# Rescheduling of the modulation (ada) chunks across the mix phase, with extra PE warm-up matmuls and a delayed V-state store

A Trainium2 kernel in raw Bass, reviewed for correctness before it was run.

## The reference

~~~python
import math
import jax, jax.numpy as jnp
from jax import lax
import numpy as np
D_MODEL = 1024
BATCH = 1
SEQ = 256
DEPTH = 1
DEC_BATCH = 8
DEC_SEQ = 4
PAST_LEN = 256
PAGE_SIZE = 128
HEAD_DIM = 64
DSA_GROUPS = ((128, 1), (512, 4), (2048, 16))
DSA_HEADS = 4
DSA_BLOCK = 128
MOBA_HEADS = 4
MOBA_BLOCK = 256
MOBA_TOPK = 3
MOBA_Q_CHUNK = 64
ROT_DIM = HEAD_DIM // 4
ROPE_THETA = 500000.0
D_FF = -(-8 * D_MODEL // (3 * 256)) * 256
N_DSA_GROUPS = len(DSA_GROUPS)
DSA_WIDTH = N_DSA_GROUPS * DSA_HEADS * HEAD_DIM
DSA_OUT = DSA_HEADS * HEAD_DIM
MOBA_WIDTH = MOBA_HEADS * HEAD_DIM
W_IN_SPLITS = [DSA_WIDTH, 2 * DSA_WIDTH, 3 * DSA_WIDTH, 3 * DSA_WIDTH + MOBA_WIDTH,
               3 * DSA_WIDTH + 2 * MOBA_WIDTH, 3 * DSA_WIDTH + 3 * MOBA_WIDTH,
               3 * DSA_WIDTH + 3 * MOBA_WIDTH + D_MODEL]
W_IN_COLS = 3 * DSA_WIDTH + 3 * MOBA_WIDTH + 2 * D_MODEL
LN_EPS = 1e-5
ALPHA = (2 * DEPTH) ** 0.25
BETA = (8 * DEPTH) ** -0.25
kernel_name = "dilated_moba_gated_deepnorm_decoder_step"
def _rope(x, pos):
    inv = jnp.exp(-math.log(ROPE_THETA) * jnp.arange(0, ROT_DIM, 2, dtype=jnp.float32) / ROT_DIM)
    ang = pos.astype(jnp.float32)[:, None] * inv[None, :]
    cos, sin = jnp.cos(ang)[:, None, :], jnp.sin(ang)[:, None, :]
    xr = x[..., :ROT_DIM].astype(jnp.float32)
    x1, x2 = xr[..., :ROT_DIM // 2], xr[..., ROT_DIM // 2:]
    rot = jnp.concatenate([x1 * cos - x2 * sin, x2 * cos + x1 * sin], axis=-1).astype(x.dtype)
    return jnp.concatenate([rot, x[..., ROT_DIM:]], axis=-1)
def _layer_norm(x, g, b):
    xf = x.astype(jnp.float32)
    mu = xf.mean(-1, keepdims=True)
    var = jnp.square(xf - mu).mean(-1, keepdims=True)
    return ((xf - mu) * lax.rsqrt(var + LN_EPS)).astype(x.dtype) * g + b
def _softmax_lse(s):
    m = s.max(-1, keepdims=True)
    p = jnp.exp(s - m)
    den = p.sum(-1, keepdims=True)
    return p / den, (m + jnp.log(den))[..., 0]
def _dilated_prompt(q, k, v, dil, n_off):
    B, S, H, E = q.shape
    L = S // dil
    Lp = -(-L // DSA_BLOCK) * DSA_BLOCK
    nb = Lp // DSA_BLOCK
    def strided(x):
        x = x.reshape(B, L, dil, H, E).transpose(0, 2, 3, 1, 4)
        x = jnp.pad(x, ((0, 0), (0, 0), (0, 0), (0, Lp - L), (0, 0)))
        return x.reshape(B, dil, H, nb, DSA_BLOCK, E)
    def with_prev(x):
        prev = jnp.pad(x, ((0, 0), (0, 0), (0, 0), (1, 0), (0, 0), (0, 0)))[:, :, :, :-1]
        return jnp.concatenate([prev, x], axis=4)
    qb = strided(q)
    kk, vv = with_prev(strided(k)), with_prev(strided(v))
    s = jnp.einsum('bghnqe,bghnke->bghnqk', qb, kk).astype(jnp.float32) * (E ** -0.5)
    qi = jnp.arange(DSA_BLOCK)[:, None]
    kj = jnp.arange(2 * DSA_BLOCK)[None, :]
    off = DSA_BLOCK + qi - kj
    blk = jnp.arange(nb)[:, None, None]
    valid = (off >= 0) & (off <= n_off) & (blk * DSA_BLOCK + kj - DSA_BLOCK >= 0)
    p, lse = _softmax_lse(jnp.where(valid, s, -jnp.inf))
    o = jnp.einsum('bghnqk,bghnke->bghnqe', p.astype(v.dtype), vv)
    o = o.reshape(B, dil, H, Lp, E)[:, :, :, :L].transpose(0, 3, 1, 2, 4).reshape(B, S, H, E)
    lse = lse.reshape(B, dil, H, Lp)[:, :, :, :L].transpose(0, 3, 1, 2).reshape(B, S, H)
    return o, lse
def _dilated_sample(q, k, v, buf, dil, n_off):
    B, T, H, E = q.shape
    Lw = buf.shape[1]
    kv = jnp.concatenate([buf, jnp.stack([k, v], axis=2)], axis=1)
    idx = Lw + jnp.arange(T)[:, None] - dil * jnp.arange(n_off + 1)[None, :]
    ok = idx >= 0
    g = kv[:, jnp.maximum(idx, 0)]
    s = jnp.einsum('bthe,btjhe->bthj', q, g[:, :, :, 0]).astype(jnp.float32) * (E ** -0.5)
    p, lse = _softmax_lse(jnp.where(ok[None, :, None, :], s, -jnp.inf))
    o = jnp.einsum('bthj,btjhe->bthe', p.astype(v.dtype), g[:, :, :, 1])
    return o, lse, kv[:, T:]
def _merge_groups(outs, lses):
    w = jax.nn.softmax(jnp.stack(lses, axis=0), axis=0)
    o = jnp.einsum('gbsh,gbshe->bshe', w, jnp.stack(outs, axis=0).astype(jnp.float32))
    return o.astype(outs[0].dtype)
def _moba_blocks(k, v):
    B, L, H, E = k.shape
    Lp = -(-L // MOBA_BLOCK) * MOBA_BLOCK
    pad = ((0, 0), (0, Lp - L), (0, 0), (0, 0))
    to_blocks = lambda x: jnp.pad(x, pad).reshape(B, Lp // MOBA_BLOCK, MOBA_BLOCK, H, E).transpose(0, 3, 1, 2, 4)
    kblk, vblk = to_blocks(k), to_blocks(v)
    kmean = kblk.astype(jnp.float32).mean(axis=3).astype(k.dtype)
    return kblk, vblk, kmean
def _moba_core(q, q_pos, kblk, vblk, kmean):
    B, Q, H, E = q.shape
    NB = kblk.shape[2]
    topk = min(MOBA_TOPK, NB)
    scale = E ** -0.5
    qh = q.transpose(0, 2, 1, 3)
    own = q_pos // MOBA_BLOCK
    gate = jnp.einsum('bhqe,bhne->bhqn', qh, kmean).astype(jnp.float32)
    past = jnp.arange(NB)[None, :] < own[:, None]
    top_s, top_i = lax.top_k(jnp.where(past, gate, -jnp.inf), topk)
    sel_ok = jnp.isfinite(top_s)
    pick = jax.vmap(jax.vmap(lambda blocks, ix: blocks[ix]))
    k_sel, v_sel = pick(kblk, top_i), pick(vblk, top_i)
    k_own, v_own = jnp.take(kblk, own, axis=2), jnp.take(vblk, own, axis=2)
    s_sel = jnp.einsum('bhqe,bhqkle->bhqkl', qh, k_sel).astype(jnp.float32) * scale
    s_sel = jnp.where(sel_ok[..., None], s_sel, -jnp.inf).reshape(B, H, Q, topk * MOBA_BLOCK)
    key_pos = own[:, None] * MOBA_BLOCK + jnp.arange(MOBA_BLOCK)[None, :]
    s_own = jnp.einsum('bhqe,bhqle->bhql', qh, k_own).astype(jnp.float32) * scale
    s_own = jnp.where(key_pos <= q_pos[:, None], s_own, -jnp.inf)
    p = jax.nn.softmax(jnp.concatenate([s_sel, s_own], axis=-1), axis=-1).astype(vblk.dtype)
    p_sel = p[..., :topk * MOBA_BLOCK].reshape(B, H, Q, topk, MOBA_BLOCK)
    p_own = p[..., topk * MOBA_BLOCK:]
    o = (jnp.einsum('bhqkl,bhqkle->bhqe', p_sel, v_sel)
         + jnp.einsum('bhql,bhqle->bhqe', p_own, v_own))
    return o.transpose(0, 2, 1, 3)
def _moba_prompt(q, k, v, pos):
    B, S, H, E = q.shape
    kblk, vblk, kmean = _moba_blocks(k, v)
    n = S // MOBA_Q_CHUNK
    qc = q.reshape(B, n, MOBA_Q_CHUNK, H, E).transpose(1, 0, 2, 3, 4)
    pc = pos.reshape(n, MOBA_Q_CHUNK)
    o = lax.map(lambda a: _moba_core(a[0], a[1], kblk, vblk, kmean), (qc, pc))
    return o.transpose(1, 0, 2, 3, 4).reshape(B, S, H, E)
def _moba_sample(q, k, v, pool, page_table, pos):
    B, T, H, E = q.shape
    past = pool[page_table].reshape(B, page_table.shape[1] * pool.shape[1], 2, H, E)
    kv = jnp.concatenate([past, jnp.stack([k, v], axis=2)], axis=1)
    kblk, vblk, kmean = _moba_blocks(kv[:, :, 0], kv[:, :, 1])
    return _moba_core(q, pos, kblk, vblk, kmean)
def _prompt_mixer(qa, ka, va, qb, kb, vb, pos):
    S = qa.shape[1]
    outs, lses, new_state = [], [], []
    for g, (win, dil) in enumerate(DSA_GROUPS):
        hs = slice(g * DSA_HEADS, (g + 1) * DSA_HEADS)
        o, l = _dilated_prompt(qa[:, :, hs], ka[:, :, hs], va[:, :, hs], dil, win // dil)
        outs.append(o)
        lses.append(l)
        new_state.append(jnp.stack([ka[:, :, hs], va[:, :, hs]], axis=2)[:, S - min(win, S):])
    ob = _moba_prompt(qb, kb, vb, pos)
    new_state.append(jnp.stack([kb, vb], axis=2))
    return _merge_groups(outs, lses), ob, new_state
def _sample_mixer(qa, ka, va, qb, kb, vb, pos, bufs, pool, page_table):
    outs, lses, new_state = [], [], []
    for g, (win, dil) in enumerate(DSA_GROUPS):
        hs = slice(g * DSA_HEADS, (g + 1) * DSA_HEADS)
        o, l, nbuf = _dilated_sample(qa[:, :, hs], ka[:, :, hs], va[:, :, hs], bufs[g], dil, win // dil)
        outs.append(o)
        lses.append(l)
        new_state.append(nbuf)
    ob = _moba_sample(qb, kb, vb, pool, page_table, pos)
    new_state.append(jnp.stack([kb, vb], axis=2))
    return _merge_groups(outs, lses), ob, new_state
def _trunk_layer(x, c, pos, mixer, w_ada, b_ada, w_in, w_pa, w_pb, w_o,
                 ln1_g, ln1_b, w_up, w_down, ln2_g, ln2_b):
    B, S, _ = x.shape
    mod = (jax.nn.silu(c) @ w_ada + b_ada).reshape(B, 6, 1, D_MODEL)
    sh1, sc1, g1, sh2, sc2, g2 = [mod[:, i] for i in range(6)]
    h = x * (1 + sc1) + sh1
    qa, ka, va, qb, kb, vb, ga, gb = jnp.split(h @ w_in, W_IN_SPLITS, axis=-1)
    heads = lambda t: t.reshape(B, S, -1, HEAD_DIM)
    qa, ka, va = _rope(heads(qa), pos), _rope(heads(ka), pos), heads(va)
    qb, kb, vb = _rope(heads(qb), pos), _rope(heads(kb), pos), heads(vb)
    oa, ob, new_state = mixer(qa, ka, va, qb, kb, vb, pos)
    merged = (jax.nn.sigmoid(ga) * (oa.reshape(B, S, DSA_OUT) @ w_pa)
              + jax.nn.sigmoid(gb) * (ob.reshape(B, S, MOBA_WIDTH) @ w_pb))
    x = _layer_norm(ALPHA * x + g1 * (merged @ w_o), ln1_g, ln1_b)
    h2 = x * (1 + sc2) + sh2
    up, gt = jnp.split(h2 @ w_up, 2, axis=-1)
    f = (jax.nn.silu(gt) * up) @ w_down
    x = _layer_norm(ALPHA * x + g2 * f, ln2_g, ln2_b)
    return x, new_state
def setup_inputs(seed: int = 0) -> dict:
    key = jax.random.key(seed)
    ks = jax.random.split(key, 24)
    f32 = jnp.float32
    nrm = lambda k, shape, s: jax.random.normal(k, shape, f32) * s
    n_pages = PAST_LEN // PAGE_SIZE
    n_used = DEC_BATCH * n_pages
    n_phys = n_used + max(1, n_used // 4)
    page_table = jax.random.permutation(ks[0], n_phys)[:n_used].reshape(DEC_BATCH, n_pages).astype(jnp.int32)
    lw = [min(w, PAST_LEN) for w, _ in DSA_GROUPS]
    return {
        'x_prompt': nrm(ks[1], (BATCH, SEQ, D_MODEL), 1.0),
        'x_sample': nrm(ks[2], (DEC_BATCH, DEC_SEQ, D_MODEL), 1.0),
        'cache_kv_a0': nrm(ks[3], (DEPTH, DEC_BATCH, lw[0], 2, DSA_HEADS, HEAD_DIM), 1.0),
        'cache_kv_a1': nrm(ks[4], (DEPTH, DEC_BATCH, lw[1], 2, DSA_HEADS, HEAD_DIM), 1.0),
        'cache_kv_a2': nrm(ks[5], (DEPTH, DEC_BATCH, lw[2], 2, DSA_HEADS, HEAD_DIM), 1.0),
        'cache_kv_b': nrm(ks[6], (DEPTH, n_phys, PAGE_SIZE, 2, MOBA_HEADS, HEAD_DIM), 1.0),
        'page_table': page_table,
        'c_prompt': nrm(ks[7], (BATCH, D_MODEL), 1.0),
        'c_sample': nrm(ks[8], (DEC_BATCH, D_MODEL), 1.0),
        'w_ada': nrm(ks[9], (DEPTH, D_MODEL, 6 * D_MODEL), 0.5 * D_MODEL ** -0.5),
        'b_ada': nrm(ks[10], (DEPTH, 6 * D_MODEL), 0.02),
        'w_in': nrm(ks[11], (DEPTH, D_MODEL, W_IN_COLS), D_MODEL ** -0.5),
        'w_pa': nrm(ks[12], (DEPTH, DSA_OUT, D_MODEL), DSA_OUT ** -0.5),
        'w_pb': nrm(ks[13], (DEPTH, MOBA_WIDTH, D_MODEL), MOBA_WIDTH ** -0.5),
        'w_o': nrm(ks[14], (DEPTH, D_MODEL, D_MODEL), BETA * D_MODEL ** -0.5),
        'ln1_g': 1.0 + nrm(ks[15], (DEPTH, D_MODEL), 0.02),
        'ln1_b': nrm(ks[16], (DEPTH, D_MODEL), 0.02),
        'w_up': nrm(ks[17], (DEPTH, D_MODEL, 2 * D_FF), D_MODEL ** -0.5),
        'w_down': nrm(ks[18], (DEPTH, D_FF, D_MODEL), BETA * D_FF ** -0.5),
        'ln2_g': 1.0 + nrm(ks[19], (DEPTH, D_MODEL), 0.02),
        'ln2_b': nrm(ks[20], (DEPTH, D_MODEL), 0.02),
    }
def reference(x_prompt, x_sample, cache_kv_a0, cache_kv_a1, cache_kv_a2, cache_kv_b, page_table,
              c_prompt, c_sample, w_ada, b_ada, w_in, w_pa, w_pb, w_o, ln1_g, ln1_b,
              w_up, w_down, ln2_g, ln2_b):
    past_len = page_table.shape[1] * cache_kv_b.shape[2]
    pos_p = jnp.arange(x_prompt.shape[1], dtype=jnp.int32)
    pos_s = past_len + jnp.arange(x_sample.shape[1], dtype=jnp.int32)
    yp, ys = x_prompt, x_sample
    states_p, states_s = [], []
    for layer in range(DEPTH):
        lw = (w_ada[layer], b_ada[layer], w_in[layer], w_pa[layer], w_pb[layer], w_o[layer],
              ln1_g[layer], ln1_b[layer], w_up[layer], w_down[layer], ln2_g[layer], ln2_b[layer])
        yp, st_p = _trunk_layer(yp, c_prompt, pos_p, _prompt_mixer, *lw)
        bufs = (cache_kv_a0[layer], cache_kv_a1[layer], cache_kv_a2[layer])
        pool = cache_kv_b[layer]
        ys, st_s = _trunk_layer(
            ys, c_sample, pos_s,
            lambda qa, ka, va, qb, kb, vb, pos: _sample_mixer(qa, ka, va, qb, kb, vb, pos, bufs, pool, page_table),
            *lw)
        states_p.append(st_p)
        states_s.append(st_s)
    kv_a0_p, kv_a1_p, kv_a2_p, kv_b_p = [jnp.stack(s, axis=0) for s in zip(*states_p)]
    kv_a0_s, kv_a1_s, kv_a2_s, kv_b_s = [jnp.stack(s, axis=0) for s in zip(*states_s)]
    return (yp, ys, kv_a0_p, kv_a1_p, kv_a2_p, kv_b_p, kv_a0_s, kv_a1_s, kv_a2_s, kv_b_s)
_drawn_inputs = setup_inputs
def setup_inputs(seed=0):
    import zlib
    import numpy as np
    out = dict(_drawn_inputs(seed))
    spreads = {}
    factors = {'cache_kv_b': 6.395, 'ln1_g': 7.707, 'ln1_b': 7.771, 'ln2_g': 8.014, 'ln2_b': 8.339}
    for name, (base, spread) in spreads.items():
        noise = np.random.default_rng([zlib.crc32(name.encode()), seed]).standard_normal(out[name].shape)
        drawn = base * np.exp(spread * noise) if base else spread * noise
        out[name] = __import__('jax').numpy.asarray(drawn.astype(out[name].dtype))
    for name, factor in factors.items():
        out[name] = (out[name] * factor).astype(out[name].dtype)
    return out
~~~

## The kernel before

This version passed the check below.

Parts that the change does not touch are left out, as marked.

~~~python
import math
from contextlib import ExitStack
import concourse.bass as bass
from concourse import mybir
from concourse.alu_op_type import AluOpType as ALU
F32 = mybir.dt.float32
F32R = mybir.dt.float32r
ACT = mybir.ActivationFunctionType
D = 1024
KT = D // 128
PROMPT = 256
DEC_B, DEC_T = 8, 4
SAMPLE = DEC_B * DEC_T
TOK = PROMPT + SAMPLE
PAST = 256
PAGE = 128
N_PAGES = PAST // PAGE
E = 64
ROT = E // 4
THETA = 500000.0
D_FF = -(-8 * D // (3 * 256)) * 256
FT = D_FF // 128
WIN = (128, 512, 2048)
DIL = (1, 4, 16)
BUF = tuple(min(w, PAST) for w in WIN)
ALPHA = 2.0 ** 0.25
EPS = 1e-5
SCALE = E ** -0.5
NEG = -1.0e30
RAW = 3
SPLIT = 4
MIX_C = (0, 1, 2, 3, 4, 5, 9, 10, 11)
# ... lines 33 to 35 left out
N_ADA_MIX = 12
FIRST_BLK, FIRST_N = 12, 6
FIRST_COLS = 128 * FIRST_N
PAB0 = GATE0 + 8
WO0 = PAB0 + 2
UP_FIRST = WO0 + 4
# ... lines 42 to 44 left out
PAIRS = D_FF // 256
def ropetables():
    import numpy as np
    inv = np.exp(np.float32(-math.log(THETA)) * np.arange(0, ROT, 2, dtype=np.float32) / np.float32(ROT)).astype(np.float32)
    pos = np.concatenate([np.arange(PROMPT), np.tile(PAST + np.arange(DEC_T), DEC_B)]).astype(np.float32)
# ... lines 50 to 86 left out
C_ID, C_ONE, C_ADA = 0, 128, 256
C_COS = C_ADA + 16
C_SIN = C_COS + TOK
C_MS = C_SIN + TOK
# ... lines 91 to 93 left out
C_EPS = C_MB1 + 256
C_SELM = C_EPS + 1
C_SEL = C_SELM + 12
C_W32 = C_SEL + SAMPLE
C_GM = C_W32 + 32
C_END = C_GM + 2
# ... lines 100 to 102 left out
    c[:, C_ID:C_ID + 128] = np.eye(128)
    c[:, C_ONE:C_ONE + 128] = 1.0 / D
    c[:, C_ADA:C_ADA + 9] = (np.arange(128) % 32)[:, None] == np.arange(9)[None, :]
    c[:, C_COS:C_COS + TOK], c[:, C_SIN:C_SIN + TOK] = ropetables()
    c[:, C_MS:C_MS + 832] = sample_mask()
    for g in range(3):
        c[:, C_MA1 + 256 + 256 * g:C_MA1 + 256 + 256 * (g + 1)] = prompt_mask(1, g)
        c[:, C_MA0 + 128 * g:C_MA0 + 128 * (g + 1)] = prompt_mask(0, g)
    c[:, C_MB1:C_MB1 + 256] = prompt_mask(1, 3)
    c[:, C_MA1:C_MA1 + 256] = prompt_mask(1, 2)
    c[:, C_EPS] = EPS
    c[:, C_W32:C_W32 + 32] = 1.0 / 32
    by_row = np.arange(128) % 32
    c[:, C_GM] = np.select([by_row < 3, by_row < 6], [-1.0, 1.0]) * (by_row % 3 != 1)
    c[:, C_GM + 1] = np.select([by_row < 3, by_row < 6], [-1.0, 1.0]) * (by_row % 3 == 1)
    b, h, t = row_of(np.arange(128))
    c[:, C_SELM:C_SELM + 8] = (b // 4 * 4 + h)[:, None] == np.arange(8)[None, :]
    c[:, C_SELM + 8:C_SELM + 12] = h[:, None] == np.arange(4)[None, :]
    c[:, C_SEL:C_SEL + SAMPLE] = (b * DEC_T + t)[:, None] == np.arange(SAMPLE)[None, :]
    return c
S_PIECES = [(0, 128), (160, 128), (288, 128), (448, 64), (544, 128), (672, 128), (128, 32), (416, 32), (512, 32), (800, 32)]
KEY_COLS = [(0, 128, 2, 0), (128, 256, 2, 160), (384, 64, 3, 0), (448, 256, 3, 96)]
NEW_AT = [(2, 128), (2, 416), (3, 64), (3, 352)]
V_PLACE = [(0, 2), (1, 2), (4, 0), (5, 0), (6, 0), (0, 3), (1, 3), (4, 1)]
SWAP = [(i + ROT // 2) % ROT if i < ROT else i for i in range(32)]
KV_LOADS = 3 + N_PAGES
KV_PLACES = 8
K_PLACE = [(0, 0), (1, 0), (2, 0), (3, 0), (7, 0), (0, 1), (1, 1), (2, 1)]
N_POOL_STORES = 8
def block_at(t, blk):
    if isinstance(blk, int):
        return t[:, blk, :]
    return t[:, bass.ds(blk, 1), :].rearrange("p a t -> p (a t)")
ADA_BANK = (6, 7, 6, 7, 6, 7, 6, 7, 6, 7, 2, 7)
ADA_BUF = (0, 1, 2, 3, 4, 0, 1, 2, 3, 4, 2, 3, 4, 2, 3, 4, 2, 4, 2, 4, 3, 2)
N_ADA_LATE = 2
MIX_ADA = [range(N_ADA0 + (4 * m + 2) // 3, N_ADA0 + (4 * m + 6) // 3) for m in range(9)]
def ada_chunk(n):
    if ADA2 <= n < ADA2 + 2:
        return 22 + n - ADA2
    return None
def n_halves(n):
    if ada_chunk(n) is not None:
        return 0
    return 1 if n >= DOWN0 and (n - DOWN0) % 6 == 5 else 2
FIRST_HALF = [sum(n_halves(m) for m in range(n)) for n in range(DOWN0 + 13)]
N_ADA_BEFORE = [sum(ada_chunk(m) is not None for m in range(n)) for n in range(DOWN0 + 13)]
H_MIX, H_GATE, H_PAB, H_WO, H_UP, H_DOWN, H_END = (FIRST_HALF[n] for n in (MIX0, GATE0, PAB0, WO0, UP_FIRST, DOWN0, DOWN0 + 12))
MOVED_BEHIND = (7, 8, 10, 16)
ROPED = (0, 1, 2, 3, 4, 5, 9, 10)
class Count:
    def __init__(self, sem):
        self.sem, self.n = sem, 0
    def up(self, ins):
        ins.then_inc(self.sem, 1)
        self.n = self.n + 1
def q_blk(g, hp):
    return 2 * g + hp if g < 3 else 18 + hp
def k_blk(g, hp):
    return 6 + 2 * g + hp if g < 3 else 20 + hp
def v_blk(g, hp):
    return 12 + 2 * g + hp if g < 3 else 22 + hp
def gate_slot(g):
    return ([22, 23, 30, 31, 24, 25, 26, 27, 28, 29, 12, 13, 14, 15, 16, 17])[g]
GATES_EARLY = 3
UNITS = [(0, t, (h,)) for t in (1, 0) for h in range(4)] + [(1, t, (h, h + 1)) for t in (1, 0) for h in (0, 2)]
N_UNITS = len(UNITS)
def rows_before(u):
    return sum(len(heads) for _, _, heads in UNITS[:u])
def keys_of(u):
    br, t, _ = UNITS[u]
    return (3 if br == 0 else 1) * 128 * (t + 1)
def cols_of(u):
# ... lines 176 to 182 left out
def groups_of(u):
    br, t, _ = UNITS[u]
    return (3,) if br else (2, 0, 1) if t and u % 2 else (0, 1, 2)
def score_col(u, i):
    br, t, _ = UNITS[u]
# ... lines 188 to 195 left out
def build(nc, x_prompt, x_sample, cache_a, cache_rows, cache_b, page_table, c_prompt, c_sample, w_ada, b_ada, w_in,
# ... lines 197 to 201 left out
    def sb(name, shape, dt=F32, offset=None):
        size = 4
        for n in shape[1:]:
            size *= n
        if offset is None:
            offset = at[0]
            at[0] += (size + 31) // 32 * 32
# ... lines 209 to 214 left out
    w_lo, _ = sb("w_lo", [128, SPLIT, 1024], F32R)
    cst, _ = sb("cst", [128, C_END])
    qkvg, o_qkvg = sb("qkvg", [128, 32, TOK])
    kvin, o_kvin = sb("kvin", [128, 2, 6, 256])
# ... lines 219 to 282 left out
    psum = nc.alloc_psum_tensor("psum", [128, 8, 512], F32)
    def sem(name):
        return nc.alloc_semaphore(name)
# ... lines 286 to 334 left out
    UP_PAIRS = 3
    UP_TRIPS = PAIRS // UP_PAIRS
# ... lines 337 to 347 left out
    def raw_half(n_static_slot, hh, by_rows):
# ... lines 349 to 352 left out
        return raw8(n_static_slot)[:, :, 128 * hh:128 * hh + 128]
    def kv_place(b, kind):
        return K_PLACE[b] if kind == 0 else V_PLACE[b]
    def kv_tiles(b, kind, tile, n=1):
        place, _ = kv_place(b, kind)
        if place == 7:
# ... lines 359 to 392 left out
    ALL = {h[0]: h for h in halves(0, DOWN0 + 12)}
    LAST = max(ALL)
# ... lines 395 to 402 left out
    ROWS_AT = {m: q // 2 for m, qs in enumerate(MIX_ADA) for q in qs if q % 2}
    PAB_BANK = (0, 1, 6, 3)
    WO_BANK = (4, 5, 0, 1, 0, 1, 0, 1)
    SHIFT_BLOCKS = 2
    SHIFT_ORDER = (4, 5, 6, 7, 0, 1, 2, 3)
    SUM_ORDER = (4, 0, 1, 2, 3, 5, 6, 7)
    IN_QUARTERS = 6
    GAINED_BANK = ((4, 5, 6), (3, 7, 0))
    STAT_BANK = 1
# ... lines 412 to 417 left out
    AHEAD = SPLIT
    UP_BANK = (0, 1, 4, 5)
# ... lines 420 to 423 left out
    def _(sp):
        sp.dma_start(ctok[0:1, :], c_prompt).then_inc(c_in, 16)
        sp.dma_start(ctok[1:9, :], c_sample).then_inc(c_in, 16)
        def free_slot(n):
            m = n - RAW
            if m >= 0 and ada_chunk(m) is not None:
                sp.wait_ge(ada_used, N_ADA0 + N_ADA_MIX + N_ADA_LATE + N_ADA_BEFORE[m] + 1)
            elif m >= 0:
                sp.wait_ge(lo_ready, FIRST_HALF[m + 1])
# ... lines 433 to 466 left out
        load_first(3)
        sp.dma_start(cst[:, C_COS:C_MS], const[:, C_COS:C_MS]).then_inc(tables_in, 16)
        sp.dma_start(pages[:], page_table.rearrange("b n -> (b n)").unsqueeze(0)).then_inc(pages_in, 16)
        page_of = []
        def look_up_pages(b):
            for j in range(N_PAGES * b, N_PAGES * b + N_PAGES):
                page_of.append(sp.value_load(pages[0:1, j:j + 1], min_val=0, max_val=cache_b.shape[0] - 1))
        def load_kv(b, kind):
            s = kv_in[kv_place(b, kind)[0]]
            sp.dma_start(kv_tiles(b, kind, 0)[:, 0, :], cache_a[0][b, :, kind, :]).then_inc(s, 16)
            sp.dma_start(kv_tiles(b, kind, 1, 2), cache_a[1][b, :, kind, :].rearrange("(n p) c -> p n c", p=128)).then_inc(s, 16)
            src = cache_a[2][b, :, kind, :].rearrange("(g r) c -> g r c", r=16)[:, 0:4, :]
            sp.dma_start(kv_tiles(b, kind, 5)[0:64, 0, :], src).then_inc(s, 16)
            for j in range(N_PAGES):
                page = page_of[N_PAGES * b + j]
                sp.dma_start(kv_tiles(b, kind, 3 + j)[:, 0, :],
                             cache_b[bass.ds(page, 1), :, kind, :].rearrange("a p c -> (a p) c")).then_inc(s, 16)
        def load_static(n):
            if ada_chunk(n) is not None:
# ... lines 486 to 511 left out
        load_start(11)
        sp.dma_start(cst[:, C_MS:C_END], const[:, C_MS:C_END]).then_inc(masks_in, 16)
        sp.wait_ge(pages_in, 16)
        look_up_pages(0)
# ... lines 516 to 546 left out
        for b in range(5, DEC_B):
            sp.wait_ge(kt_turned, b)
            load_kv(b, 0)
        load_static(GATE0 + 3)
        load_static(GATE0 + 4)
        for b in range(2):
            sp.wait_ge(kt_turned, 14 + b)
            load_kv(b, 1)
        load_static(GATE0 + 5)
# ... lines 556 to 597 left out
    def mm3(out, hi_l, lo_l, hi_r, lo_r, start, stop):
        nc.tensor.matmul(out, hi_l, hi_r, start=start, stop=False, skip_group_check=True)
        nc.tensor.matmul(out, hi_l, lo_r, start=False, stop=False, skip_group_check=True)
        return nc.tensor.matmul(out, lo_l, hi_r, start=False, stop=stop, skip_group_check=True)
    def unit_mm(pe, nb, slot, bank, rhs_ready=None, before=0):
        pe.wait_ge(lo_ready, nb + 1)
        wh, wl = part(w_hi, slot, False), part(w_lo, slot, False)
        for k in range(KT):
            if rhs_ready is not None:
                pe.wait_ge(rhs_ready, before + k + 1)
            mm = mm3(psum[:, bank, 0:TOK], wh[:, k, :], wl[:, k, :], act_hi[:, k, :], act_lo[:, k, :], k == 0, k == KT - 1)
        mm.then_inc(half_used, 1)
    def ada_mm(pe, q, src, arrived, need):
        i, a = q // 2, q % 2
        pe.wait_ge(arrived, need)
        if a == 0 and i >= 2:
            pe.wait_ge(ada_mod, i - 1)
        for kk in range(4):
            mm = nc.tensor.matmul(psum[32 * kk:32 * kk + 32, ADA_BANK[i], :], c_z[:, 4 * a + kk, :], src[:, kk, :],
                                  start=(a == 0), stop=(a == 1), skip_group_check=True)
        mm.then_inc(ada_used, 1)
    def ada_first(pe, q):
        i, a, src = q // 2, q % 2, ada_s[ADA_BUF[q]][:].rearrange("p k n -> p (k n)")
        pe.wait_ge(start_in[ADA_BUF[q]], 16 * ADA_BUF[:q + 1].count(ADA_BUF[q]))
        if a == 0 and i >= 2:
            pe.wait_ge(ada_mod, i - 1)
        for kk in range(KT):
            mm = nc.tensor.matmul(psum[32 * (kk % 4):32 * (kk % 4) + 32, ADA_BANK[i], 256 * a:256 * a + 256], c_z[:, kk, :],
                                  src[:, 256 * kk:256 * kk + 256], start=(kk < 4), stop=(kk >= 4), skip_group_check=True)
        mm.then_inc(ada_used, 1)
    def ada_start(pe, q):
# ... lines 629 to 631 left out
    def ada_turn(pe, i):
        pe.wait_ge(ada_row, i + 1)
        for hh in range(4):
            mm = nc.tensor.transpose(psum[:, ADA_BANK[i], 128 * hh:128 * hh + 128], rowbuf[:, i % 2, 128 * hh:128 * hh + 128], ident)
        mm.then_inc(ada_turned, 1)
    def first_mm(pe, k, q0=0, q1=FIRST_N):
# ... lines 638 to 640 left out
        for q in range(q0, q1):
            c = 128 * q
            mm = mm3(psum[:, q, 0:TOK], w_hi[:, k % SPLIT, c:c + 128], w_lo[:, k % SPLIT, c:c + 128], act_hi[:, k, :], act_lo[:, k, :],
                     k == 0, k == KT - 1)
            if k == KT - 1 and q < FIRST_N - 1:
                mm.then_inc(first_done, 1)
        if q1 == FIRST_N:
            mm.then_inc(half_used, 1)
    def kv_pieces():
        return [(0, 128, 0), (1, 128, 160), (2, 128, 288), (5, 64, 448), (3, 128, 544), (4, 128, 672)]
    @block.tensor
    def _(pe):
        def keep_warm(n):
            for _ in range(n):
                nc.tensor.matmul(psum[:, 5, 0:256], ident, cst[:, 0:256], start=True, stop=True, skip_group_check=True)
        pe.wait_ge(const_in, 16)
        pe.wait_ge(c_in, 32)
        for k in range(KT):
            mm = nc.tensor.transpose(psum[:, 0, 9 * k:9 * k + 9], ctok[:, 128 * k:128 * k + 128], cst[0:9, 0:9])
        mm.then_inc(turned_c, 1)
        keep_warm(3)
        pe.wait_ge(rows_in, 48)
        nc.tensor.transpose(psum[:, 1, 0:64], rows[:, :], cst[0:64, 0:64]).then_inc(turned_rows, 1)
        def turn_x():
            pe.wait_ge(x_in, 16)
            for t in range(2):
                for k in range(KT):
                    mm = nc.tensor.transpose(psum[:, 1 + 2 * t + k // 4, 128 * (k % 4):128 * (k % 4) + 128],
                                             x_tok[:, t, 128 * k:128 * k + 128], ident)
                    if k % 4 == 3:
                        mm.then_inc(turned_x, 1)
            pe.wait_ge(xs_in, 16)
            for k in range(KT):
                mm = nc.tensor.transpose(psum[:, 0, SAMPLE * k:SAMPLE * k + SAMPLE],
                                         x_tok[0:SAMPLE, 2, 128 * k:128 * k + 128], cst[0:SAMPLE, 0:SAMPLE])
            mm.then_inc(turned_x, 1)
        pe.wait_ge(c_ready, 1)
        ada_first(pe, 0)
        keep_warm(4)
        pe.wait_ge(rows_ready, 1)
        turn_x()
        ada_first(pe, 1)
        keep_warm(1)
        ada_turn(pe, 0)
        ada_first(pe, 2)
        keep_warm(1)
        first_mm(pe, 0)
        ada_first(pe, 3)
        first_mm(pe, 1, 0, 3)
        ada_turn(pe, 1)
        first_mm(pe, 1, 3, FIRST_N)
        ada_first(pe, 4)
        ada_first(pe, 5)
        first_mm(pe, 2, 0, 3)
        ada_turn(pe, 2)
        first_mm(pe, 2, 3, FIRST_N)
        ada_first(pe, 6)
        first_mm(pe, 3)
        ada_first(pe, 7)
        first_mm(pe, 4, 0, 3)
        ada_turn(pe, 3)
        first_mm(pe, 4, 3, FIRST_N)
        for k in range(5, KT):
            first_mm(pe, k)
        for m in range(9):
            for q in MIX_ADA[m]:
                ada_start(pe, q)
            for hh in range(2):
                nb = H_MIX + 2 * m + hh
                pe.wait_ge(acc_free[hh], m + 1)
                unit_mm(pe, nb, nb % SPLIT, hh)
                if hh == 0 and m in ROWS_AT:
                    ada_turn(pe, ROWS_AT[m])
        for j in range(8):
            g, hp = j // 2, j % 2
            if j == 0:
                pe.wait_ge(v_free, 4)
            if j == 1:
                pe.wait_ge(acc_free[0], 10)
                pe.wait_ge(acc_free[1], 10)
            for kind in range(2):
                bank = 2 * (1 - j % 2) + kind
                if kind == 0:
                    if g == 3:
                        pe.wait_ge(acc_free[hp], 10)
                    elif g == 0:
                        pe.wait_ge(acc_free[hp], 1)
                    if j >= 2:
                        pe.wait_ge(v_tok, j - 1)
                else:
                    pe.wait_ge(roped, k_blk(g, hp) + 1 if g < 3 else 15 + hp)
                    if j >= 2:
                        pe.wait_ge(k_tok, j - 1)
                blk = (v_blk if kind == 0 else k_blk)(g, hp)
                for t in range(2):
                    nc.tensor.transpose(psum[:, bank, 128 * t:128 * t + 128], qkvg[:, blk, 128 * t:128 * t + 128], ident)
                nc.tensor.transpose(psum[0:SAMPLE, bank, 256:384], qkvg[:, blk, PROMPT:TOK], ident).then_inc(tok_turned, 1)
        pe.wait_ge(ada_mod, 10)
        def keys_turn(i):
            half, hp, q = i // 8, i // 4 % 2, i % 4
# ... lines 741 to 747 left out
            for n, (tile, nr, _) in enumerate(kv_pieces()):
                bank = 4 + 2 * (q % 2) + (n >= 3)
                col = 128 * n if n < 3 else (0, 64, 192)[n - 3]
                mm = nc.tensor.transpose(psum[:, bank, col:col + nr], kv_tiles(b, 0, tile)[0:nr, 0, 128 * hp:128 * hp + 128],
                                         cst[0:nr, 0:nr])
            mm.then_inc(kt_turned, 1)
        def sample_scores(quad):
            half, hp = quad // 2, quad % 2
# ... lines 756 to 761 left out
            for g, (c0, n, bank, o0) in enumerate(KEY_COLS):
                for q in range(4):
                    mm = nc.tensor.matmul(psum[32 * q:32 * q + 32, bank, o0:o0 + n], qz[:, g, hp, q, 16 * half:16 * half + 32],
                                          keys_at(q)[:, c0:c0 + n], start=(quad == 0 and g in (0, 2)), stop=(quad == 3),
                                          skip_group_check=True)
            mm.then_inc(scored_s, 1)
        def new_scores():
            pe.wait_ge(new_keys, 24)
            for g, (bank, o0) in enumerate(NEW_AT):
                for hp in range(2):
                    nc.tensor.matmul(psum[:, bank, o0:o0 + SAMPLE], q_rows[:, g, hp, :], newk[:, hp, g, :], start=False, stop=(hp == 1),
                                     skip_group_check=True)
        def gate(g):
            pe.wait_ge(acc_free[g % 2], 10 + g // 2)
# ... lines 776 to 783 left out
        def sample_probs_turn():
            pe.wait_ge(prob_s, 2)
            for n, (c0, nc_) in enumerate(S_PIECES):
                mm = nc.tensor.transpose(psum[0:nc_, 5 + n // 4, 128 * (n % 4):128 * (n % 4) + 128],
                                         s_prb[:, c0:c0 + nc_], ident)
                if n in (3, 7, 9):
                    mm.then_inc(probT_turned, 1)
# ... lines 791 to 1008 left out
        def z2_turn(m):
            pe.wait_ge(z2_ready, max(m + 1, 4))
            for t in range(3):
# ... lines 1012 to 1014 left out
                nc.tensor.transpose(psum[0:nt, bank, c:c + 128],
                                    xT[:, m, 128 * t:128 * t + nt], ident).then_inc(z2_turned, 1)
        def z2_gain(t, half):
            nt = 128 if t < 2 else SAMPLE
            for m in range(4 * half, 4 * half + 4):
                c = 128 * (m % 4)
                nc.tensor.matmul(psum[0:nt, GAINED_BANK[half][t], c:c + 128], xT[:, m, 128 * t:128 * t + nt], diag[:, m, :],
                                 start=(m % 4 == 0), stop=False, skip_group_check=True)
        def stats_turn():
            pe.wait_ge(stat_ready, 1)
            nc.tensor.transpose(psum[0:96, STAT_BANK, 0:128], stat_cols[:].rearrange("p t c -> p (t c)").bitcast(F32), ident).then_inc(stat_turned, 1)
            pe.wait_ge(stat_kept, 1)
        def y_sums(t):
            for half in range(2):
                nc.tensor.matmul(psum[:, GAINED_BANK[half][t], :], stat_rows[32 * t:32 * t + 6, :],
                                 gain_rows[32 * t:32 * t + 6, 512 * half:512 * half + 512],
                                 start=False, stop=True, skip_group_check=True).then_inc(y_full, 1)
        def down_mm(hcol, kk, m):
            nb = H_DOWN + 11 * hcol + kk // 2
# ... lines 1034 to 1042 left out
        for hcol in range(2):
            for kk in range(0, FT if hcol == 0 else FT - 6, 2):
                pe.wait_ge(lo_ready, H_DOWN + 11 * hcol + kk // 2 + 1)
                if hcol == 0:
                    pe.wait_ge(f_lo_ready, kk + 2)
                if hcol == 0 and kk == 0:
                    pe.wait_ge(ada_mod, 12)
                if hcol == 1 and kk == 0:
                    pe.wait_ge(f_ready, 2 * PAIRS)
                for m in range(4):
                    down_mm(hcol, kk, m)
                if hcol == 1 and kk == 4:
                    for m in range(4):
                        z2_turn(m)
# ... lines 1057 to 1077 left out
    def _(act):
        act.dma_start(cst[:, 0:C_COS], const[:, 0:C_COS]).then_inc(const_in, 16)
        act.dma_start(rows[0:48, :], b_ada.rearrange("a (j p) -> (a j) p", p=128)).then_inc(rows_in, 16)
        act.dma_start(rows[48:56, :], ln1_g.rearrange("a (j p) -> (a j) p", p=128)).then_inc(rows_in, 16)
        act.dma_start(rows[56:64, :], ln1_b.rearrange("a (j p) -> (a j) p", p=128)).then_inc(rows_in, 16)
        act.wait_ge(turned_c, 1)
        act.wait_ge(c_zero, 1)
        nc.scalar.activation(c_z[:, :, 0:9], psum[:, 0, 0:72].rearrange("p (k c) -> p k c", c=9), ACT.Silu).then_inc(c_ready, 1)
        def ada_rows(i):
            act.wait_ge(ada_used, 2 * i + 2)
            nc.scalar.activation(rowbuf[:, i % 2, :], psum[:, ADA_BANK[i], :], ACT.Copy).then_inc(ada_row, 1)
        def h_leading(k):
            act.wait_ge(h_ready, k + 1)
            nc.scalar.activation(act_hi[:, k, :], qkvg[:, k, :], ACT.Copy).then_inc(h_hi, 1)
        for j in range(2):
            act.wait_ge(turned_x, j + 1)
            nc.scalar.activation(xT[:, 4 * j:4 * j + 4, 0:128], psum[:, 1 + j, :].rearrange("p (k c) -> p k c", c=128),
                                 ACT.Copy).then_inc(x_ready_act, 1)
        for p in range(4):
            if p != 1:
                ada_rows(p)
            hi_static(act, 2 * p)
            hi_static(act, 2 * p + 1)
            if p == 1:
                ada_rows(p)
            h_leading(2 * p)
            h_leading(2 * p + 1)
        for nb in range(8, 10):
            hi_static(act, nb)
        for q in (0, 2, 4):
            act.wait_ge(first_done, q + 1)
            nc.scalar.activation(qkvg[:, FIRST_BLK + q, :], psum[:, q, 0:TOK], ACT.Copy).then_inc(acc_free[0] if q == 0 else v_free, 1)
        hi_static(act, 10)
        hi_static(act, 11)
        for m, c in enumerate(MIX_C):
            for hh in range(2):
                nb = H_MIX + 2 * m + hh
                if hh == 0 and ROWS_AT.get(m) is not None:
                    ada_rows(ROWS_AT[m])
                if c in ROPED:
                    act.wait_ge(half_used, nb + 1)
                    nc.scalar.activation(qkvg[:, 2 * c + hh, :], psum[:, hh, 0:TOK], ACT.Copy).then_inc(evicted, 1)
                if nb + AHEAD < H_GATE + 2:
                    hi_static(act, nb + AHEAD)
        for j in range(8):
            act.wait_ge(tok_turned, 2 * j + 1)
            bank = 2 * (1 - j % 2)
            nc.scalar.activation(tok[:, 0:2, 1, 128 * j:128 * j + 128],
                                 psum[:, bank, 0:256].rearrange("p (t c) -> p t c", t=2), ACT.Copy)
            nc.scalar.activation(tok[0:SAMPLE, 2, 1, 128 * j:128 * j + 128], psum[0:SAMPLE, bank, 256:384],
                                 ACT.Copy).then_inc(v_tok, 1)
        def gate_copy(g):
            act.wait_ge(half_used, H_GATE + g + 1)
            if g == 0:
                act.wait_ge(tok_turned, 16)
            nc.scalar.activation(qkvg[:, gate_slot(g), :], psum[:, g % 2, 0:TOK], ACT.Copy).then_inc(acc_free[g % 2], 1)
        for i in range(16):
            act.wait_ge(kt_turned, i + 1)
            if i >= 4:
                act.wait_ge(scored_s, i // 4)
            nc.scalar.activation(keys_at(i % 4)[:, 0:384], psum[:, 4 + 2 * (i % 2), 0:384], ACT.Copy).then_inc(kt_x, 1)
            if i in (5, 7):
                hi_static(act, H_GATE + i // 2)
            if i in (5, 9, 13):
                gate_copy(i // 4 - 1)
            if i in (11, 13):
                hi_static(act, H_GATE + (i - 3) // 2)
        for br, (c0, c1) in enumerate(((0, 544), (544, 832))):
            act.wait_ge(max_s, br + 1)
            nc.scalar.activation(s_prb[:, c0:c1], s_msk[:, c0:c1], ACT.Exp, bias=small[:, 4 + br:5 + br], scale=SCALE,
                                 accum_out=small[:, 6 + br:7 + br]).then_inc(exp_s, 1)
        def softmax_exp(u):
            if u >= 2:
                act.wait_ge(turned, u - 1)
            if u == 0:
                act.wait_ge(probT_turned, 3)
            for i in range(len(UNITS[u][2])):
                r, n = rows_before(u) + i, keys_of(u)
                act.wait_ge(maxed, r + 1)
# ... lines 1157 to 1242 left out
        act.wait_ge(var_ready, 1)
        nc.scalar.activation(rstd[:], off_sq[:], ACT.Sqrt, bias=cst[:, C_EPS:C_EPS + 1]).then_inc(std_ready, 1)
        ada_rows(10)
        ada_rows(11)
# ... lines 1247 to 1295 left out
        for t in range(3):
            nt = 128 if t < 2 else SAMPLE
            act.wait_ge(var2, t + 1)
            nc.scalar.activation(small[0:nt, 51 + 2 * t:52 + 2 * t], small[0:nt, 51 + 2 * t:52 + 2 * t], ACT.Sqrt,
                                 bias=cst[0:nt, C_EPS:C_EPS + 1]).then_inc(std2, 1)
        act.wait_ge(stat_turned, 1)
        nc.scalar.activation(stat_rows[:], psum[0:96, STAT_BANK, 0:128], ACT.Copy).then_inc(stat_kept, 1)
# ... lines 1303 to 1309 left out
    def _(dve):
        V = nc.vector
# ... lines 1312 to 1320 left out
        def ada_add(i):
# ... lines 1322 to 1326 left out
            if i < 4:
                V.tensor_tensor(mod[:, 0:16, :].rearrange("p (s m) c -> p s m c", s=2)[:, :, 2 * i:2 * i + 2, :],
                                summed.rearrange("p (s m) c -> p s m c", s=2),
                                lnp[:, 0:16].rearrange("p (s m) -> p s m", s=2)[:, :, 2 * i:2 * i + 2].unsqueeze(3)
                                .broadcast_to([128, 2, 2, 9]), ALU.add).then_inc(ada_mod, 1)
                return
            V.tensor_tensor(mod[:, 4 * j:4 * j + 4, :], summed,
                            lnp[:, 4 * j:4 * j + 4].unsqueeze(2).broadcast_to([128, 4, 9]), ALU.add).then_inc(ada_mod, 1)
        def modulate_samples(dst, src, k, sh, sc):
            by_b = lambda i: mod[:, 8 * i + k:8 * i + k + 2, 1:9].unsqueeze(3).broadcast_to([128, 2, DEC_B, DEC_T])
# ... lines 1337 to 1346 left out
        def modulate_pair(p):
            dve.wait_ge(ada_mod, p + 1)
            modulate_samples(qkvg, xT, 2 * p, 0, 1)
            modulate_prompt(qkvg, xT, 2 * p, 0, 1, h_ready)
# ... lines 1351 to 1385 left out
        def rope_first(ru, hh, turn):
            dve.wait_ge(evicted, ru + 1)
            V.stream_shuffle(rope_t[:, hh, :], psum[:, hh, 0:TOK], SWAP).then_inc(acc_free[hh], 1)
            dve.wait_ge(acc_free[hh], turn + 1)
            V.tensor_tensor(rope_t[:, hh, :], rope_t[:, hh, :], cst[:, C_SIN:C_SIN + TOK], ALU.mult).then_inc(sin_done, 1)
        def rope_last(blk, ru, hh):
            dve.wait_ge(sin_done, ru + 1)
# ... lines 1393 to 1433 left out
        for i in range(16):
            dve.wait_ge(kt_turned, i + 1)
            if i >= 4:
                dve.wait_ge(scored_s, i // 4)
# ... lines 1438 to 1442 left out
            if i == 9:
                dve.wait_ge(ada_mod, 10)
                gain, bias = (lnp[:, c:c + 8].unsqueeze(2).broadcast_to([128, 8, 9]) for c in (48, 56))
                link(V.tensor_tensor(mod_t[:, :, :], mod[:, 32:40, :], bias, ALU.mult))
# ... lines 1447 to 1654 left out
        def second(hcol, first=0, last=4):
            for m in range(first, last):
# ... lines 1657 to 1660 left out
                residual(4 * hcol + m, down_bank(hcol, m), 5, z2_ready)
        dve.wait_ge(ada_mod, 12)
        for nb in range(H_DOWN, H_DOWN + 11):
            if nb == H_DOWN + 6:
                dve.wait_ge(gain_split, 1)
                link(V.tensor_tensor(gain_lo[:], gain_raw[:], gain_hi[:].bitcast(F32), ALU.subtract))
                link(V.tensor_scalar(gain_raw[:], gain_hi[:].bitcast(F32), cst[0:96, C_GM:C_GM + 1], None, ALU.mult))
                V.scalar_tensor_tensor(gain_rows[:], gain_lo[:].bitcast(F32), cst[0:96, C_GM + 1:C_GM + 2], gain_raw[:],
                                       ALU.mult, ALU.add).then_inc(gain_ready, 1)
                V.memset(stat_cols[:].bitcast(F32), 0.0)
# ... lines 1671 to 1702 left out
        V.reciprocal(small[0:SAMPLE, 62:63], small[0:SAMPLE, 55:56]).then_inc(rs2, 1)
        dve.wait_ge(rs2, 2)
        for t in range(3):
            nt = 128 if t < 2 else SAMPLE
            dve.wait_ge(y_full, 2 * t + 2)
            V.tensor_scalar(y_tok[0:nt, t, 512:D], psum[0:nt, GAINED_BANK[1][t], :], small[0:nt, 60 + t:61 + t], None,
                            ALU.mult).then_inc(y_done, 1)
    @block.gpsimd
    def _(pool):
        nc.gpsimd.memset(c_z[:], 0.0).then_inc(c_zero, 1)
        nc.gpsimd.memset(qz[:], 0.0).then_inc(qz_zero, 1)
        nc.gpsimd.memset(q_rows[:], 0.0).then_inc(qz_zero, 1)
        def cos_mult(blk, ru):
            pool.wait_ge(evicted, ru + 1)
            nc.gpsimd.tensor_tensor(block_at(qkvg, blk), block_at(qkvg, blk), cst[:, C_COS:C_COS + TOK], ALU.mult).then_inc(cos_done, 1)
        pool.wait_ge(tables_in, 16)
        with pool.Fori(0, 12) as i:
            cos_mult(i, i)
        for blk in range(18, 22):
            cos_mult(blk, blk - 6)
        pool.wait_ge(roped, 16)
        pool.wait_ge(qz_zero, 2)
        for g in range(4):
            for hp in range(2):
                nc.gpsimd.tensor_copy(newk[:, hp, g, :], qkvg[:, k_blk(g, hp), PROMPT:TOK]).then_inc(new_keys, 1)
        for h2 in range(2):
            pool.wait_ge(new_keys, 8 * h2 + 8)
            for g in range(4):
                for hp in range(2):
                    dst = q_rows[E * h2:E * h2 + E, g, hp, :].rearrange("p (q s c) -> p q s c", s=2, c=16)
                    src = qkvg[E * h2:E * h2 + E, q_blk(g, hp), PROMPT:TOK].rearrange("p (s q t) -> p q s t", s=2, t=4)
                    nc.gpsimd.tensor_copy(dst[:, :, :, 8 * hp + 4 * h2:8 * hp + 4 * h2 + 4], src).then_inc(new_keys, 1)
        pool.wait_ge(new_keys, 24)
        nc.gpsimd.tensor_scalar(xT[:], xT[:], ALPHA, None, ALU.mult).then_inc(x_scaled, 1)
        for kind, turned_to, done in ((0, k_tok, stored_k), (1, v_tok, stored_v)):
            pool.wait_ge(turned_to, 8)
            for g in range(4):
                lo = PROMPT - (min(WIN[g], PROMPT) if g < 3 else PROMPT)
                cols = slice(256 * g, 256 * g + 256)
                dst = kv_prompt[g].rearrange("(t p) s c -> p t s c", p=128)
                pool.dma_start(dst[:, :, kind, :], tok[:, lo // 128:2, kind, cols]).then_inc(done, 16)
                dst = kv_sample[g][:, (BUF[g] - DEC_T if g < 3 else 0):, 256 * kind:256 * kind + 256]
                src = tok[0:SAMPLE, 2, kind, 256 * g:256 * g + 256]
                pool.dma_start(dst, src).then_inc(done, 16)
        def move_rows(b):
            for g in range(3):
                pool.dma_start(kv_sample[g][bass.ds(b, 1), 0:BUF[g] - DEC_T, :],
                               cache_rows[g][bass.ds(b, 1), DEC_T:BUF[g], :]).then_inc(moved, 16)
        for b, gates in enumerate(MOVED_BEHIND):
            pool.wait_ge(half_used, H_GATE + gates)
            move_rows(b)
        for m in range(4):
            pool.wait_ge(gated_ready, 4 + m + 1)
            nc.gpsimd.tensor_tensor(qkvg[:, m, :], qkvg[:, m, :], gated[:, m, :], ALU.add).then_inc(merged, 1)
        pool.wait_ge(shift_ready, 1)
        for m in SHIFT_ORDER:
            if m < 4:
                pool.wait_ge(z_ready, m + 1)
            nc.gpsimd.tensor_tensor(xT[:, m, :], xT[:, m, :], shift[:], ALU.subtract).then_inc(shifted, 1)
        steps = Count(pool_step)
        def step(ins):
            steps.up(ins)
            pool.wait_ge(pool_step, steps.n)
        xs = xT[:, :, PROMPT:TOK]
        pool.wait_ge(off_ready, 2)
        nc.gpsimd.tensor_tensor(xs, xs, off_mean[:, PROMPT:TOK].unsqueeze(1).broadcast_to([128, KT, SAMPLE]),
                                ALU.subtract).then_inc(centred_s, 1)
        def centre(m):
            x2 = xT[:, m:m + 2, 0:PROMPT]
            nc.gpsimd.tensor_tensor(x2, x2, off_mean[:, 0:PROMPT].unsqueeze(1).broadcast_to([128, 2, PROMPT]),
                                    ALU.subtract).then_inc(centred, 1)
        def h2_sample(k0, k1):
            nk = k1 - k0
# ... lines 1776 to 1794 left out
        nc.gpsimd.memset(gain_raw[:], 0.0).then_inc(cleared, 1)
        pool.dma_start(gain_cols[:], ln2_g.rearrange("a (j p) -> p (a j)", p=128), allow_slow_non_contiguous=True).then_inc(ln_rows_in, 16)
        pool.wait_ge(cleared, 1)
        for t in range(3):
# ... lines 1799 to 1801 left out
        for m in range(KT):
            nc.gpsimd.tensor_scalar(diag[:, m, :], ident, gain_cols[:, m:m + 1], None, ALU.mult).then_inc(diag_ready, 1)
        with pool.Fori(len(MOVED_BEHIND), DEC_B) as b:
            pool.wait_ge(half_used, b * 9 + (H_UP + 12 - 9 * len(MOVED_BEHIND)))
            move_rows(b)
    ctx.close()
_INS = ["x_prompt", "x_sample", "cache_kv_a0", "cache_kv_a1", "cache_kv_a2", "cache_kv_b", "page_table", "c_prompt", "c_sample",
        "w_ada", "b_ada", "w_in", "w_pa", "w_pb", "w_o", "ln1_g", "ln1_b", "w_up", "w_down", "ln2_g", "ln2_b"]
_OUTS = [(1, PROMPT, D), (DEC_B, DEC_T, D)] + \
        [(1, 1, min(w, PROMPT), 2, 4, E) for w in WIN] + [(1, 1, PROMPT, 2, 4, E)] + \
        [(1, DEC_B, b, 2, 4, E) for b in BUF] + [(1, DEC_B, DEC_T, 2, 4, E)]
def kernel(**inputs):
# ... lines 1814 to 1818 left out
    for name in _INS:
        v = np.ascontiguousarray(inputs[name])
        arrays[f"in_{name}"] = v
        a[name] = nc.dram_tensor(f"in_{name}", v.shape, mybir.dt.from_np(v.dtype), kind="ExternalInput").ap()
    arrays["in_const"] = constants()
    const = nc.dram_tensor("in_const", (128, C_END), F32, kind="ExternalInput").ap()
    outs = [nc.dram_tensor(f"out_{i}", shape, F32, kind="ExternalOutput").ap() for i, shape in enumerate(_OUTS)]
# ... lines 1826 to 1838 left out
~~~

## The change

The change smooths the start of the kernel. It spells out which ada chunk runs with which mix block, with chunk 13 now one block later, and moves ScalarE's evacuation of ada rows so that row 9 is copied at the end of block 7. Dummy matmuls fill two PE gaps so that the array clock stays up during the first projection. The prompt and sample V stores on the Pool queue are held until fourteen key transposes are done, so that they do not compete with the cache loads.

~~~diff
--- before.py
+++ after.py
@@ -135,9 +135,9 @@
     return t[:, bass.ds(blk, 1), :].rearrange("p a t -> p (a t)")
 ADA_BANK = (6, 7, 6, 7, 6, 7, 6, 7, 6, 7, 2, 7)
 ADA_BUF = (0, 1, 2, 3, 4, 0, 1, 2, 3, 4, 2, 3, 4, 2, 3, 4, 2, 4, 2, 4, 3, 2)
 N_ADA_LATE = 2
-MIX_ADA = [range(N_ADA0 + (4 * m + 2) // 3, N_ADA0 + (4 * m + 6) // 3) for m in range(9)]
+MIX_ADA = ((8, 9), (10,), (11,), (12,), (13, 14), (15,), (16, 17), (18,), (19,))
 def ada_chunk(n):
     if ADA2 <= n < ADA2 + 2:
         return 22 + n - ADA2
     return None
@@ -681,16 +681,20 @@
         turn_x()
         ada_first(pe, 1)
         keep_warm(1)
         ada_turn(pe, 0)
+        keep_warm(3)
         ada_first(pe, 2)
         keep_warm(1)
         first_mm(pe, 0)
         ada_first(pe, 3)
         first_mm(pe, 1, 0, 3)
         ada_turn(pe, 1)
         first_mm(pe, 1, 3, FIRST_N)
         ada_first(pe, 4)
+        pe.wait_ge(ada_mod, 2)
+        for _ in range(2):
+            nc.tensor.matmul(psum[:, ADA_BANK[1], 0:256], ident, cst[:, 0:256], start=True, stop=True, skip_group_check=True)
         ada_first(pe, 5)
         first_mm(pe, 2, 0, 3)
         ada_turn(pe, 2)
         first_mm(pe, 2, 3, FIRST_N)
@@ -1111,13 +1115,15 @@
         hi_static(act, 11)
         for m, c in enumerate(MIX_C):
             for hh in range(2):
                 nb = H_MIX + 2 * m + hh
-                if hh == 0 and ROWS_AT.get(m) is not None:
+                if hh == 0 and 0 < m < 8 and m in ROWS_AT:
                     ada_rows(ROWS_AT[m])
                 if c in ROPED:
                     act.wait_ge(half_used, nb + 1)
                     nc.scalar.activation(qkvg[:, 2 * c + hh, :], psum[:, hh, 0:TOK], ACT.Copy).then_inc(evicted, 1)
+                if m == 7 and hh == 1:
+                    ada_rows(ROWS_AT[8])
                 if nb + AHEAD < H_GATE + 2:
                     hi_static(act, nb + AHEAD)
         for j in range(8):
             act.wait_ge(tok_turned, 2 * j + 1)
@@ -1735,8 +1741,10 @@
         pool.wait_ge(new_keys, 24)
         nc.gpsimd.tensor_scalar(xT[:], xT[:], ALPHA, None, ALU.mult).then_inc(x_scaled, 1)
         for kind, turned_to, done in ((0, k_tok, stored_k), (1, v_tok, stored_v)):
             pool.wait_ge(turned_to, 8)
+            if kind == 1:
+                pool.wait_ge(kt_turned, 14)
             for g in range(4):
                 lo = PROMPT - (min(WIN[g], PROMPT) if g < 3 else PROMPT)
                 cols = slice(256 * g, 256 * g + 256)
                 dst = kv_prompt[g].rearrange("(t p) s c -> p t s c", p=128)
~~~

## The check

The check is the build for the chip, then a run in the instruction-level simulator with its race detector on. The run must end, and the outputs must be finite and agree with the reference within bounds. The ways it can end:

A. it passes
B. a data race: two accesses to the same memory (SBUF, PSUM or DRAM) that nothing orders, a PSUM bank conflict among them
C. a semaphore race: a wait that different increments can meet, or an increment or clear that is not ordered with a wait and can change what the wait sees
D. deadlock or hang: instructions wait on each other for ever, whether the build finds the cycle, the simulator stops, or the run times out
E. NaN or inf turns up in an output or on the way
F. wrong values: finite, but they differ from the reference by more than the check allows
G. a read of memory that was never written or still holds another tile's data, or an access out of bounds
H. the build refuses the kernel: no space, an operand or instruction that the hardware rules do not allow, or a check of the builder such as low-precision accumulation
I. the chip stops the program with an error

## The review, before the run

**Chunk table.** The old formula gives (8,9), (10), (11), (12,13), (14), (15), (16,17), (18), (19). The new tuple moves only chunk 13, from m=3 to m=4. All twelve chunks 8..19 stay, in order. `ROWS_AT` becomes {0:4, 2:5, 4:6, 5:7, 6:8, 8:9}; key 0 still maps to row 4.

**`ada_row`, producer ScalarE, consumer PE.** This is the place that deserves the least trust. The PE side is unchanged: `if hh == 0 and m in ROWS_AT: ada_turn(pe, ROWS_AT[m])`. `ada_turn` starts with `pe.wait_ge(ada_row, i + 1)`. At m=0 that is row 4, so PE needs `ada_row` >= 5.

On ScalarE, `for p in range(4)` issues rows 0 to 3, which makes `ada_row` 4. The mix loop used to issue row 4 at m=0, hh=0. The new guard is `if hh == 0 and 0 < m < 8 and m in ROWS_AT`, which excludes m=0 as well as m=8. Row 9 is given a new home, `if m == 7 and hh == 1: ada_rows(ROWS_AT[8])`. Row 4 gets none.

The ScalarE code from the start of its block through the mix loop is shown without a gap and has no other `ada_rows(4)`. Before the change the calls were 0..3, 4..9, 10 and 11, exactly twelve, so no hidden call can have been covering row 4.

**Trace from there.** `hi_static(act, 11)` precedes the loop and the loop continues with `nb + AHEAD`, so `H_MIX` is 8. The eight `first_mm` passes leave `half_used` at 8.
- PE, m=0: chunks 8 and 9, then `unit_mm` for hh=0 makes `half_used` 9. Then `ada_turn(4)` waits for `ada_row` >= 5, and the value is 4.
- ScalarE, m=0, hh=0: c=0 is in `ROPED`, so it waits for `half_used` >= 9, copies, and goes on through `hi_static`. At hh=1 it waits for `half_used` >= 10.
- The tenth increment comes from PE's hh=1 `unit_mm`, which stands behind `ada_turn(4)`. The next `ada_row` increment would be `ada_rows(5)` at m=2 on ScalarE, behind that wait.

Each engine waits for the other, with nothing else to raise either semaphore. VectorE, Pool and the loads then stall behind them.

**Row 9 at m=7, hh=1.** It waits for `ada_used` >= 20. PE issues chunk 19 at the start of m=8, before that block's units, and it has a=1. The weights of m=8, hh=0 were prepared at m=6. This move is safe by itself.

**Chunk 13 at m=4.** `ada_rows(6)` at m=4 waits for 14 uses, which PE reaches at the head of m=4. Chunk 14 is in the other bank (7). The load that reuses buffer 2 for chunk 16 comes later; its place on the SP queue is not shown, a small doubt.

**`keep_warm(3)`.** It writes bank 5, which nobody reads before `first_mm` starts q=5 there with `start`. PE order covers it. `cst[:, 0:256]` is covered by `const_in`. Safe.

**Dummy matmuls into `ADA_BANK[1]`.** Bank 7 last held row 1, and `pe.wait_ge(ada_mod, 2)` orders them after VectorE's use. It is the same wait that chunk 6 (i=3) already uses. Chunk 6 restarts the bank with `start=(kk < 4)`, so the leftover values are not added. `ada_add(1)` needs only `ada_turn(1)`, issued earlier, so this wait closes no cycle that is visible.

**Pool wait `kt_turned` >= 14.** Sixteen increments exist in the end, so the count can be met. Whether anything before the fourteenth needs `stored_v` is not shown; it is much later than the stall.

**Shapes, dtypes, numerics.** Nothing else changes in operands or layouts, so there is no reason for a build refusal or an unwritten read before the stall.

Chances: A 2%, B 1%, C 1%, D 94%, E 0.5%, F 0.5%, G 0.5%, H 0.5%, I 0%.

Forecast: D

## The result

The version deadlocked.

~~~text
DeadlockException: Deadlock detected!
simulate(): machine quiescent with 17 timeline(s) still parked — deadlock:
  core 0 I-1068: parked on DeviceAcquire { device: Engine { engine: PE, component: WAIT_STAGE }, role: OTHER, parts: DeviceParts { mask: 65535, mode: 0 } }
  core 0 I-1068: parked on SemWait { wait: SyncWait { sync_type: semaphore, id: 146, ant_name: Some("ada_row"), wait_mode: sem_ge_imm, wait_value: Some(5), wait_reg: None }, receive_overhead_ns: 29 }
  core 0 I-1069: parked on DeviceAcquire { device: Engine { engine: PE, component: WAIT_STAGE }, role: OTHER, parts: DeviceParts { mask: 65535, mode: 0 } }
  core 0 I-1070: parked on DeviceAcquire { device: Engine { engine: PE, component: WAIT_STAGE }, role: OTHER, parts: DeviceParts { mask: 65535, mode: 0 } }
  core 0 I-1071: parked on DeviceAcquire { device: Engine { engine: PE, component: WAIT_STAGE }, role: OTHER, parts: DeviceParts { mask: 65535, mode: 0 } }
  core 0 I-1073: parked on DeviceAcquire { device: Engine { engine: PE, component: WAIT_STAGE }, role: OTHER, parts: DeviceParts { mask: 65535, mode: 0 } }
  core 0 I-238: parked on SemWait { wait: SyncWait { sync_type: semaphore, id: 126, ant_name: Some("lo_ready"), wait_mode: sem_ge_imm, wait_value: Some(14), wait_reg: None }, receive_overhead_ns: 0 }
  core 0 I-4623: parked on SemWait { wait: SyncWait { sync_type: semaphore, id: 127, ant_name: Some("half_used"), wait_mode: sem_ge_imm, wait_value: Some(10), wait_reg: None }, receive_overhead_ns: 8 }
  core 0 I-4625: parked on DeviceAcquire { device: Engine { engine: Activation, component: WAIT_STAGE }, role: OTHER, parts: DeviceParts { mask: 65535, mode: 0 } }
  core 0 I-5568: parked on SemWait { wait: SyncWait { sync_type: semaphore, id: 152, ant_name: Some("evicted"), wait_mode: sem_ge_imm, wait_value: Some(2), wait_reg: None }, receive_overhead_ns: 7 }
  core 0 I-5570: parked on DeviceAcquire { device: Engine { engine: DVE, component: WAIT_STAGE }, role: OTHER, parts: DeviceParts { mask: 65535, mode: 0 } }
  core 0 I-5572: parked on DeviceAcquire { device: Engine { engine: DVE, component: WAIT_STAGE }, role: OTHER, parts: DeviceParts { mask: 65535, mode: 0 } }
  core 0 I-5574: parked on DeviceAcquire { device: Engine { engine: DVE, component: WAIT_STAGE }, role: OTHER, parts: DeviceParts { mask: 65535, mode: 0 } }
  core 0 I-6964: parked on SemWait { wait: SyncWait { sync_type: semaphore, id: 152, ant_name: Some("evicted"), wait_mode: sem_ge_reg, wait_value: None, wait_reg: Some("Pool_tmp_6677") }, receive_overhead_ns: 8 }
  Core 0: ACT waits for PE, PE waits for ACT.
[cut]
~~~

## The repair

A later version passed the same check. Against the failing version:

~~~diff
--- before.py
+++ after.py
@@ -1105,18 +1105,19 @@
             if p == 1:
                 ada_rows(p)
             h_leading(2 * p)
             h_leading(2 * p + 1)
         for nb in range(8, 10):
             hi_static(act, nb)
         for q in (0, 2, 4):
             act.wait_ge(first_done, q + 1)
             nc.scalar.activation(qkvg[:, FIRST_BLK + q, :], psum[:, q, 0:TOK], ACT.Copy).then_inc(acc_free[0] if q == 0 else v_free, 1)
+        ada_rows(ROWS_AT[0])
         hi_static(act, 10)
         hi_static(act, 11)
         for m, c in enumerate(MIX_C):
             for hh in range(2):
                 nb = H_MIX + 2 * m + hh
                 if hh == 0 and 0 < m < 8 and m in ROWS_AT:
                     ada_rows(ROWS_AT[m])
                 if c in ROPED:
                     act.wait_ge(half_used, nb + 1)
~~~

## Why

The fault is a lost call. ScalarE's mix loop used to run `if hh == 0 and ROWS_AT.get(m) is not None: ada_rows(ROWS_AT[m])`. The new guard is `if hh == 0 and 0 < m < 8 and m in ROWS_AT:`, which excludes both ends of the table.

The upper end got a new place, `if m == 7 and hh == 1: ada_rows(ROWS_AT[8])`. The lower end got none. `MIX_ADA[0]` is `(8, 9)`, so `ROWS_AT[0]` is 9 // 2 = 4, and row 4 was no longer copied out of PSUM.

The consumer did not change. PE still runs `if hh == 0 and m in ROWS_AT: ada_turn(pe, ROWS_AT[m])`, and `ada_turn` opens with `pe.wait_ge(ada_row, i + 1)`.

Code order on ScalarE:
- The `for p in range(4)` loop calls `ada_rows` for rows 0 to 3, so `ada_row` is 4.
- The three block copies and `hi_static` for 8 to 11 follow.
- At m=0, hh=0 it waits for `half_used` >= 9, copies, and raises `evicted` to 1.
- At m=0, hh=1 it waits for `half_used` >= 10.
- Its next `ada_rows` is row 5, at m=2.

Code order on PE:
- At m=0 it runs chunks 8 and 9, then `unit_mm` for hh=0, which raises `half_used` to 9.
- `ada_turn(pe, 4)` waits for `ada_row` >= 5.
- `unit_mm` for hh=1, whose last matmul would raise `half_used` to 10, comes after it.

So PE waits for an increment that ScalarE reaches only at m=2. ScalarE waits for an increment that PE gives only behind its own wait. The message shows both numbers: I-1068 on `ada_row` with 5 and I-4623 on `half_used` with 10. The last line printed before the cut reads "Core 0: ACT waits for PE, PE waits for ACT."

The waits on `evicted` follow from this, since only one eviction ran: I-5568 wants 2, and I-6964 compares with a register whose value is not printed. I-238 waits for `lo_ready` 14, a semaphore that `free_slot` on the load queue waits on. The code that raises `lo_ready` is left out, so that this is a consequence too is inferred.

The repair is one line, `ada_rows(ROWS_AT[0])`, placed after the three block copies and before `hi_static(act, 10)`. It raises `ada_row` to 5 before ScalarE enters the mix loop.

Its own wait is `ada_used` >= 10, met by chunks 8 and 9, which PE issues at the head of m=0, ahead of the first `unit_mm`. The copies that free the accumulators and `hi_static` for 8 and 9 already stand before the new line. What is shown therefore gives no new cycle; the waits inside `ada_start` and `hi_static` are left out.

This is a cure. Each row 0 to 11 again has one producer call: 0 to 3 in the first loop, 4 at the new line, 5 to 8 at m=2, 4, 5 and 6, 9 at m=7, then 10 and 11. No wait was weakened.

The repair leaves the moved chunk 13, the warm-up matmuls, `pe.wait_ge(ada_mod, 2)`, the row 9 move and the Pool wait as they were, and that version passed. With row 4 copied again, none of them stops the run. Putting m=0 back under the guard would also restore the count; not run.

The evidence does not settle whether the rescheduling gained any time.

## On a chip

The harm would be the same on a chip: PE and ScalarE would sit at semaphore waits that nothing can meet, and the run would end at the execution timeout. This rests on the code's own waits and on the Trainium skill's "Debugging Trainium Hangs", which lists an unsatisfiable set of semaphore waits among the causes of kernel hangs.

## The review in hindsight

The review was right in both letter and mechanism. The deciding step was to evaluate the new guard at both ends of `ROWS_AT` and to look for a new home for each excluded key: "Row 9 is given a new home" and "Row 4 gets none."

It then ruled out a substitute call by counting the twelve rows of the old version. It traced both engines through m=0 with real values, and those are the values in the message: `ada_row` 5 on PE and `half_used` 10 on ScalarE.

The other suspicions were closed by line, or marked as resting on code that is left out. The later pass kept all those lines, which agrees with the review.

## What to carry to other kernels

When a loop guard is narrowed so that end trips can be moved elsewhere, list every trip it now excludes and find the line that does its work. Compare the producer's condition with the consumer's: here PE kept `m in ROWS_AT` while ScalarE's condition shrank, so the counts differed by one. For each semaphore, write down the value reached at each wait in program order, because an increment that comes later on an engine already waiting for the consumer is no help.
